# A change to a kernel

A Trainium2 kernel in Tile for eight cores. Each change is traced through the code before it is run; then its result is given, and at the end why.

## The inputs

From the reference program:

~~~python
D_MODEL = 1024
BATCH = 1
SEQ = 256
DEPTH = 2
GRID_W = 64
HEAD_DIM = 64
RMS_EPS = 1e-6
NEG_INF = -1e30
Q_BLOCK = 128
A_HEADS = 4
NA_ROWS_MAX = 8
NA_COLS = 16
B_HEADS = 4
DILATED_BRANCHES = ((128, 1), (512, 4), (2048, 16))
C_HEADS = 8
C_KV_HEADS = 2
ROPE_THETA = 10000.0
A_W = A_HEADS * HEAD_DIM
B_W = B_HEADS * HEAD_DIM
C_W = C_HEADS * HEAD_DIM
C_KV_W = C_KV_HEADS * HEAD_DIM
MIX_W = A_W + B_W + C_W
IN_SPLITS = (A_W, A_W, A_W, B_W, B_W, B_W, C_W, C_KV_W, C_KV_W)
IN_COLS = sum(IN_SPLITS)
N_GROUPS = 4
EXPERTS_PER_GROUP = 8
N_EXPERTS = N_GROUPS * EXPERTS_PER_GROUP
TOP_K_IN_GROUP = 2
D_EXPERT = 512
MOE_BLOCK = 256
kernel_name = "hybrid_na_dilated_gqa_hiermoe_encoder"
_drawn_inputs = setup_float32
def setup_float32(seed: int = 0) -> dict:
    key = jax.random.key(0)
    ks = jax.random.split(key, 16)
    f32 = jnp.float32
    nrm = jax.random.normal
    return {
        "x": nrm(ks[0], (BATCH, SEQ, D_MODEL), f32),
        "norm1_g": 1.0 + 0.05 * nrm(ks[1], (DEPTH, D_MODEL), f32),
        "w_in": nrm(ks[2], (DEPTH, D_MODEL, IN_COLS), f32) * D_MODEL ** -0.5,
        "qk_norm_g": 1.0 + 0.05 * nrm(ks[3], (DEPTH, 3, 2, HEAD_DIM), f32),
        "na_rpb": 0.1 * nrm(ks[4], (DEPTH, A_HEADS, 2 * NA_ROWS_MAX - 1, 2 * NA_COLS - 1), f32),
        "mix_norm_g": 1.0 + 0.05 * nrm(ks[5], (DEPTH, MIX_W), f32),
        "w_out": nrm(ks[6], (DEPTH, MIX_W, D_MODEL), f32) * MIX_W ** -0.5,
        "norm2_g": 1.0 + 0.05 * nrm(ks[7], (DEPTH, D_MODEL), f32),
        "w_router_group": nrm(ks[8], (DEPTH, D_MODEL, N_GROUPS), f32) * D_MODEL ** -0.5,
        "b_router_group": 0.01 * nrm(ks[9], (DEPTH, N_GROUPS), f32),
        "w_router_expert": nrm(ks[10], (DEPTH, D_MODEL, N_EXPERTS), f32) * D_MODEL ** -0.5,
        "b_router_expert": 0.01 * nrm(ks[11], (DEPTH, N_EXPERTS), f32),
        "w_gate": nrm(ks[12], (DEPTH, N_EXPERTS, D_MODEL, D_EXPERT), f32) * D_MODEL ** -0.5,
        "w_up": nrm(ks[13], (DEPTH, N_EXPERTS, D_MODEL, D_EXPERT), f32) * D_MODEL ** -0.5,
        "w_down": nrm(ks[14], (DEPTH, N_EXPERTS, D_EXPERT, D_MODEL), f32) * D_EXPERT ** -0.5,
    }
def setup_float32(seed=0):
    import zlib
    import numpy as np
    out = dict(_drawn_inputs(seed))
    spreads = {}
    factors = {'b_router_group': 5.938, 'b_router_expert': 3.823}
    for name, (base, spread) in spreads.items():
        noise = np.random.default_rng([zlib.crc32(name.encode()), seed]).standard_normal(out[name].shape)
        drawn = base * np.exp(spread * noise) if base else spread * noise
        out[name] = jnp.asarray(drawn.astype(out[name].dtype))
    for name, factor in factors.items():
        out[name] = (out[name] * factor).astype(out[name].dtype)
    return out
def setup_inputs():
    return {k: jnp.asarray(v).astype(jnp.bfloat16) for k, v in setup_float32(0).items()}
~~~

## The kernel

This version passes the check below. Parts that the changes do not touch are left out, as marked.

~~~python
import contextlib
import ml_dtypes
import numpy as np
import concourse.bass as bass
import concourse.tile as tile
from concourse import mybir
BF = mybir.dt.bfloat16
F32 = mybir.dt.float32
I32 = mybir.dt.int32
U32 = mybir.dt.uint32
ALU = mybir.AluOpType
ACT = mybir.ActivationFunctionType
X = mybir.AxisListType.X
XY = mybir.AxisListType.XY
ALLC = ("core_a", "core_b", "hbm")
ENG4 = (mybir.EngineType.PE, mybir.EngineType.Activation, mybir.EngineType.DVE, mybir.EngineType.Pool)
PUMP = ((12, 8, 35, 1), (2, 13, 7, 99))
W1 = (21, 0)
PAD = (14, 0)
GROUPS = [list(range(8))]
EPS = 1e-6
CAP = 96
def input_shard_spec():
    return {
        "x": (None, None, ALLC),
        "norm1_g": (None, ALLC),
        "norm2_g": (None, ALLC),
        "w_out": (None, None, ALLC),
        "w_router_group": (None, ALLC, None),
        "w_router_expert": (None, ALLC, None),
        "w_gate": (None, ALLC, None, None),
        "w_up": (None, ALLC, None, None),
        "w_down": (None, ALLC, None, None),
    }
def _pack(cols, dt):
    off, out, o = {}, [], 0
    for k, v in cols.items():
        off[k] = (o, v.shape[1])
        o += v.shape[1]
        out.append(np.broadcast_to(v, (128, v.shape[1])))
    return np.concatenate(out, 1).astype(dt), off
def _const_f32():
    p = np.arange(128)
    cols = {}
    n_freq = 16
    inv = 10000.0 ** (-np.arange(n_freq) / n_freq)
    cos = np.zeros((128, 2, 2, 2, 16))
    sin = np.zeros((128, 2, 2, 2, 16))
    for j in range(2):
        t = 128 * j + p
        for ax, pos in enumerate((t // 64, t % 64)):
            ang = pos[:, None].astype(np.float32) * inv[None].astype(np.float32)
            cos[:, j, ax, 0] = cos[:, j, ax, 1] = np.cos(ang)
            sin[:, j, ax, 0] = -np.sin(ang)
            sin[:, j, ax, 1] = np.sin(ang)
    cols["cos"] = cos.reshape(128, 128)
    cols["sin"] = sin.reshape(128, 128)
    return _pack(cols, np.float32)
def _const_bf():
    p = np.arange(128)
    cols = {}
    cols["ident"] = np.eye(128)
    cols["tri"] = (p[:, None] < p[None, :]).astype(np.float32)
    cols["ones"] = np.ones((128, 128))
    cols["iota"] = np.arange(288.0)[None]
    return _pack(cols, ml_dtypes.bfloat16)
def _core_tables():
# ... lines 68 to 70 left out
    for core in range(8):
        for j in range(2):
            q = 128 * j + p
            if core < 4:
# ... lines 75 to 78 left out
                b = np.where(ok, 0.0, -1e30)
            else:
                h = core - 4
                slope = 2.0 ** (-8.0 * (h + 1) / 4)
# ... lines 83 to 90 left out
    for core in range(4):
        for hh in range(2):
            for u in range(64):
                flip[core, 64 * hh + 63 - u, 64 * hh + u] = 1.0
    full = np.concatenate([tabs.reshape(8, 128, 1024), flip], 2).astype(ml_dtypes.bfloat16)
    iot = np.zeros((8, 128, 8), np.uint32)
# ... lines 97 to 100 left out
def kernel(tc, ins, outs):
# ... lines 102 to 110 left out
    with contextlib.ExitStack() as ctx:
        const = ctx.enter_context(tc.sbuf_pool(name="const", bufs=1))
        wexp = ctx.enter_context(tc.sbuf_pool(name="wexp", bufs=5))
        wattn = ctx.enter_context(tc.sbuf_pool(name="wattn", bufs=2))
        ex = ctx.enter_context(tc.sbuf_pool(name="ex", bufs=1))
        sb = ctx.enter_context(tc.sbuf_pool(name="sb", bufs=1))
        sm = ctx.enter_context(tc.sbuf_pool(name="sm", bufs=1))
        psm = ctx.enter_context(tc.psum_pool(name="psm", bufs=4))
        psg = ctx.enter_context(tc.psum_pool(name="psg", bufs=1))
        pst = ctx.enter_context(tc.psum_pool(name="pst", bufs=2))
        gub = [psg.tile([128, 512], F32, name=f"gub{i}") for i in range(2)]
        for g in gub:
            nc.vector.memset(g[:], 0.0)
        def mmt(shape, dt=F32, name="mmt"):
            return psm.tile(shape, dt, tag="mm", name=name)
        def tt(shape, dt=F32, name="tt"):
            return pst.tile(shape, dt, tag="t", name=name)
        cf = const.tile([128, cf_np.shape[1]], F32, name="cf")
        cb = const.tile([128, cb_np.shape[1]], BF, name="cb")
        def CF(k):
            o, n = cf_off[k]
            return cf[:, o:o + n]
        def CB(k):
            o, n = cb_off[k]
            return cb[:, o:o + n]
        ident = CB("ident")
        xin = const.tile([128, 2, 128], BF, name="xin")
# ... lines 138 to 140 left out
        gnb = const.tile([128, 4], BF, name="gnb")
# ... lines 142 to 146 left out
        def after(i, name):
            tc.add_manual_dep(i.ins, name, mybir.DependencyInfo(mybir.DependencyClass.Sync, mybir.DependencyReason.DATA), reason="pace")
        def small(out, in_):
            small_q.append((out, in_))
        last = [None]
        def flush(n=99):
            for o, i_ in small_q[:n]:
                last[0] = nc.sync.dma_start(out=o, in_=i_)
            del small_q[:n]
        def bulk(out, in_, pace=True):
            i = nc.sync.dma_start(out=out, in_=in_)
            if gate[0] is not None:
                after(i, gate[0])
                gate[0] = None
            if pace and len(bulk_q) >= depth[0]:
                after(i, bulk_q[-depth[0]].ins.name)
            bulk_q.append(i)
            flush(1)
        win_t, wout_t, gqk_t, rp_t, wr_t, rb_t, g2_t = [], [], [], [], [], [], []
        def load_win(l):
            win = wattn.tile([128, 8, 384], BF, name="win", bufs=1)
            win_t.append(win)
            w = ins["w_in"][l].rearrange("(k p) n -> p k n", p=128)
            ab = (pid // 4) * 768 + (pid % 4) * 64
            starts = [ab, pid * 64 + 1536, ab + 256, (pid // 4) * 64 + 2048, ab + 512, (pid // 4) * 64 + 2176]
            for i, s in enumerate(starts):
                bulk(win[:, :, 64 * i:64 * i + 64], w[:, :, bass.ds(s, 64)], pace=l > 0)
                yield
        def load_small(l):
            gq = wattn.tile([128, 4, 64], BF, name="gq")
# ... lines 177 to 180 left out
            rp = wattn.tile([128, 2, 256], BF, name="rp")
            for r in range(4):
                off = l * 1860 + (pid % 4) * 465 + ((7 - r) * 31 + 15 - 63)
                a = bass.AP(tensor=ins["na_rpb"], offset=off, ap=[[1, 64], [31, 4], [1, 64]])
                hh = r % 2
                small(rp[64 * hh:64 * hh + 64, r // 2, :].rearrange("p (a b) -> p a b", a=4), a)
            rp_t.append(rp)
        def load_small2(l):
            wrb = wattn.tile([128, 36], BF, name="wrb")
# ... lines 190 to 192 left out
            rbb = wattn.tile([128, 40], BF, name="rbb")
# ... lines 194 to 197 left out
            g2 = wattn.tile([128, 128], BF, name="g2")
            small(g2[:], ins["norm2_g"][l:l + 1, :].broadcast_to([128, 128]))
            g2_t.append(g2)
        def load_wout(l):
            wo = wattn.tile([128, 8, 128], BF, name="wo")
            wout_t.append(wo)
            for s in range(2):
                bulk(wo[64 * s:64 * s + 64, :, :], ins["w_out"][l, 512 * s:512 * s + 512, :].rearrange("(r d) n -> d r n", d=64))
                yield
        wts = [[[None] * 3 for _ in range(4)] for _ in range(2)]
        def load_w(l, e, kind, halves=False):
            name = ("wg", "wu", "wd")[kind]
            dst = wexp.tile([128, 4, 1024] if kind == 2 else [128, 8, 512], BF, name=name)
            wts[l][e][kind] = dst
            kk = dst.shape[1]
            v = ins[("w_gate", "w_up", "w_down")[kind]][l, e].rearrange("(k p) n -> p k n", p=128)
            for hh in range(4):
                ks, ns = slice(hh * kk // 4, (hh + 1) * kk // 4), slice(None)
                if halves:
                    ks, ns = slice(2 * (hh % 2), 2 * (hh % 2) + 2), slice(512 * (hh // 2), 512 * (hh // 2) + 512)
                bulk(dst[:, ks, ns], v[:, ks, ns])
                yield
        def stream():
            yield from load_wout(0)
            load_small2(0)
            for e in range(4):
                for kind in range(2):
                    yield from load_w(0, e, kind)
            for _ in zip(*[load_w(0, e, 2, True) for e in range(4)]):
                for _ in range(4):
                    yield
# ... lines 229 to 234 left out
            for e in range(1, 4):
                for kind in range(2):
                    yield from load_w(1, e, kind)
            for _ in zip(*[load_w(1, e, 2, True) for e in range(1, 4)]):
                for _ in range(3):
                    yield
        pieces = stream()
        def pump(n, ins_=None, d=5):
            depth[0] = d
            if ins_ is not None:
                gate[0] = ins_.ins.name
            for _ in range(n):
                if next(pieces, pieces) is pieces:
                    assert not small_q
                    break
        tab = const.tile([128, 1152], BF, name="tab")
        flip = tab[:, 1024:1152]
        iot = const.tile([128, 8], U32, name="iot")
        mg = const.tile([128, 2], BF, name="mg")
# ... lines 254 to 273 left out
        small(iot[:], iot_d[bass.ds(pid, 1)].rearrange("o p a -> (o p) a"))
        pump(PUMP[0][0])
        rel = const.tile([128, 1], F32, name="rel")
        blk = const.tile([128, 2], F32, name="blk")
# ... lines 278 to 280 left out
        nhalf = const.tile([128, 8], F32, name="nhalf")
        nc.vector.memset(nhalf[:], -0.5)
        gn = const.tile([128, 4], F32, name="gn")
        mgf = const.tile([128, 2], F32, name="mgf")
        hTall = ex.tile([128, 8, 256], BF, name="hTall")
        OTall = ex.tile([128, 8, 256], BF, name="OTall")
        h2all = ex.tile([128, 8, 256], BF, name="h2all")
        yrc = [ex.tile([128, 8, 128], BF, name=f"yrc{j}") for j in range(2)]
        lga = [ex.tile([128, 8, 82], F32, name="lga")] * 2
        s1a = [ex.tile([128, 9, 2], F32, name=f"s1a{l}") for l in range(2)]
        for l in range(2):
            nc.vector.memset(s1a[l][:, 8], EPS)
        s2a = [ex.tile([128, 8, 4], F32, name=f"s2a{l}") for l in range(2)]
# ... lines 294 to 297 left out
        AG = "R p f -> S p R f"
        x2 = sb.tile([128, 2, 128], F32, name="x2")
        neg1 = const.tile([128, 2], F32, name="neg1")
        nc.vector.memset(neg1[:], -1.0)
        eps2 = const.tile([128, 2, 2], F32, name="eps2")
        nc.vector.memset(eps2[:, :, 0], EPS / 4)
        nc.vector.memset(eps2[:, :, 1], EPS / 8)
        with tc.collective(replica_groups=GROUPS, shared_outs=[t[:] for t in shared] + [t[:, 0:8] for t in s1a] + hTj + OTj, sems=23) as cc, \
                tc.manual_schedule(engines={*ENG4, mybir.EngineType.SP}):
            sems = cc.sems
            def send(dst, src, sem):
                cc.remote_dma_broadcast_einops(dst, src, remote_sem=sem, repeat=AG)
            def recv(dst, sem):
                cc.wait_inc(sem, 16, acquire=[dst])
            def powm(r, v, shape):
                nh = nhalf[:, 0:int(np.prod(shape[1:]))]
                if len(shape) == 3:
                    nh = nh.rearrange("p (a b) -> p a b", a=shape[1])
                nc.gpsimd.tensor_tensor(r, v, nh, ALU.pow)
            def warm(n, early=False):
                src = xin[:].rearrange("p a b -> p (a b)") if early else cb[:, 0:384]
                for _ in range(n):
                    nc.tensor.matmul(gub[0][:, 0:src.shape[1]], lhsT=ident, rhs=src, start=True, stop=True)
            iw = sb.tile([128, 2, 136], BF, name="iw")
            identf = sb.tile([128, 128], F32, name="identf")
# ... lines 323 to 325 left out
            def gain_tables(l, engs):
                eng = engs[0]
                gq = gqk_t[l]
                gtab = sb.tile([128, 2, 4, 64], F32, name="gtab")
                gsin = sb.tile([128, 2, 2, 64], F32, name="gsin")
                gs = sb.tile([128, 4, 64], F32, name="gs")
                eng.tensor_scalar(gs[:, 0:2, :], gq[:, 0:2, :], 0.125, None, ALU.mult)
                eng.tensor_copy(gs[:, 2:4, :], gq[:, 2:4, :])
                gc = gs[:, 1:4:2, :]
                gv = gc.rearrange("p q (a s f) -> p q a s f", a=2, s=2)
                for j in range(2):
                    eng = engs[j]
                    eng.tensor_copy(gtab[:, j, 0:4:2, :], gs[:, 0:4:2, :])
                    eng.tensor_tensor(gtab[:, j, 1:4:2, :], gc,
                                            CF("cos")[:, 64 * j:64 * j + 64].unsqueeze(1).broadcast_to([128, 2, 64]), ALU.mult)
                    sv = CF("sin")[:, 64 * j:64 * j + 64].rearrange("p (a s f) -> p a s f", a=2, s=2)
                    ov = gsin[:, j].rearrange("p q (a s f) -> p q a s f", a=2, s=2)
                    for s in range(2):
                        eng.tensor_tensor(ov[:, :, :, s, :], gv[:, :, :, 1 - s, :],
                                                sv[:, :, s, :].unsqueeze(1).broadcast_to([128, 2, 2, 16]), ALU.mult)
                tabs.append((gtab, gsin))
            x1T = None
            for l in range(2):
                S = sems[10 * l:10 * l + 10]
                xgT = sb.tile([128, 256], BF, name="xgT")
                ss1 = sm.tile([128, 2], F32, name="ss1")
                if l == 0:
# ... lines 353 to 357 left out
                    for j in range(2):
                        js = slice(128 * j, 128 * j + 128)
                        nc.vector.tensor_scalar(xgT[:, js], pxf[:, js], gn[:, 0:1], None, ALU.mult)
                        send(hTj[j], xgT[:, js], S[8 * j])
                    nc.gpsimd.tensor_copy(x2[:], xin[:])
                else:
                    for j in range(2):
                        recv(yrc[j][:], Sp[6 + j])
                        js = slice(128 * j, 128 * j + 128)
                        if j == 0:
                            pxs = sm.tile([128, 128], F32, name="pxs", tag="junk")
                            nc.vector.tensor_reduce(pxs[:], yrc[0][:].rearrange("p r t -> p t r"), X, ALU.add)
                        else:
                            pxs = mmt([128, 128], name="px")
                            for R in range(8):
                                nc.tensor.matmul(pxs[:], lhsT=ident, rhs=yrc[1][:, R, :], start=(R == 0), stop=(R == 7))
                        i = nc.vector.scalar_tensor_tensor(xgT[:, js], pxs[:], gn[:, 1:2], x1gT[:, js], ALU.mult, ALU.add)
                        send(hTj[j], xgT[:, js], S[8 * j])
                    pump(PUMP[1][0], i, 2)
                    x2 = sb.tile([128, 2, 128], F32, name="x2")
                    for j in range(2):
# ... lines 379 to 382 left out
                for j in range(2):
                    jk1 = sm.tile([128, 128], F32, name="jk1", tag="junk")
                    nc.scalar.activation(jk1[:], (x2 if l else xin)[:, j], ACT.Square, scale=1.0 / 32, accum_out=ss1[:, j:j + 1])
                send(s1a[l][:, 0:8], ss1[:], S[1])
                if l:
                    pump(PUMP[1][1], nc.gpsimd.memset(rel[:], 0.0))
                warm(W1[l], l == 0)
                pps, sqs = [], []
                for j in range(2):
                    recv(hTj[j], S[8 * j])
                    pp = mmt([128, 256], name="proj")
                    for R in range(8):
                        nc.tensor.matmul(pp[:], lhsT=hTj[j][:, R, :], rhs=win_t[l][:, R, 0:256],
# ... lines 396 to 398 left out
                for j in range(2):
                    for R in range(8):
                        nc.tensor.matmul(pv_[:, j], lhsT=hTj[j][:, R, :], rhs=win_t[l][:, R, 256:384],
                                         start=(R == 0), stop=(R == 7))
                sca = [mmt([128, 256], name=f"scA{j}") for j in range(2)]
                for j in range(2):
                    nc.tensor.matmul(sca[j][:], lhsT=ident, rhs=tab[:, 256 * j:256 * j + 256], start=True, stop=False)
# ... lines 406 to 409 left out
                v1 = sm.tile([128, 2], F32, name="v1")
                ev1 = sm.tile([128, 2], F32, name="ev1")
                i = nc.vector.tensor_reduce(v1[:], s1a[l][:].rearrange("p r j -> p j r"), X, ALU.add)
                nc.vector.tensor_scalar(ev1[:], v1[:], EPS, None, ALU.mult)
                r1 = sm.tile([128, 2], F32, name="r1")
                powm(r1[:], v1[:], [128, 2])
# ... lines 416 to 418 left out
                qkT = sb.tile([128, 2, 2, 128], BF, name="qkT")
                V = sb.tile([128, 2, 128], BF, name="V")
                r4s, uns = [], []
                def norm_a(j):
                    sq = sm.tile([128, 4, 64], F32, name="sqp", tag="s1k", bufs=4)
                    nc.scalar.activation(sq[:].rearrange("p a b -> p (a b)"), pps[j][:, 0:256], ACT.Square)
                    ss4 = sm.tile([128, 4], F32, name="ss4", bufs=2)
                    nc.vector.tensor_reduce(ss4[:], sq[:], X, ALU.add)
                    r4 = sm.tile([128, 4], F32, name="r4", bufs=2)
                    r4v = sm.tile([128, 4], F32, name="r4v", bufs=2)
                    nc.vector.tensor_scalar(r4v[:], ss4[:], 1.0 / 64, ev1[:, j:j + 1], ALU.mult, ALU.add)
                    powm(r4[:], r4v[:], [128, 4])
                    r4s.append(r4)
                def rope(j):
                    un = sm.tile([128, 4, 64], F32, name="un", tag="s1k", bufs=4)
                    ppv = pps[j][:, 0:256].rearrange("p (i d) -> p i d", i=4)
                    nc.vector.tensor_tensor(un[:], ppv, gtab[:, j], ALU.mult)
                    cs = sm.tile([128, 2, 64], F32, name="cs", bufs=2)
                    pv = ppv[:, 1:4:2, :].rearrange("p q (a s f) -> p q a s f", a=2, s=2)
                    csv = cs[:].rearrange("p q (a s f) -> p q a s f", a=2, s=2)
                    gsv = gsin[:, j].rearrange("p q (a s f) -> p q a s f", a=2, s=2)
                    for s in range(2):
                        nc.vector.tensor_tensor(csv[:, :, :, s, :], pv[:, :, :, 1 - s, :], gsv[:, :, :, s, :], ALU.mult)
                    uns.append((un, cs))
                def rope_add(j):
                    un, cs = uns[j]
                    nc.vector.tensor_tensor(un[:, 1:4:2, :], un[:, 1:4:2, :], cs[:], ALU.add)
                def norm_b(j):
                    qk = sm.tile([128, 4, 64], BF, name="qk", bufs=2)
                    nc.vector.tensor_tensor(qk[:], uns[j][0][:], r4s[j][:].unsqueeze(2).broadcast_to([128, 4, 64]), ALU.mult)
                    pq = tt([128, 2, 128], BF, name="pq")
                    for i in range(2):
                        nc.tensor.transpose(pq[:, i, :], qk[:].rearrange("p a b -> p (a b)")[:, 128 * i:128 * i + 128], ident)
                    return pq
# ... lines 453 to 458 left out
                for j in range(2):
                    nc.scalar.activation(V[:, j, :], pv_[:, j], ACT.Copy, scale=r1[:, j:j + 1])
                pq = norm_b(0)
                nc.scalar.copy(qkT[:, :, 0, :], pq[:])
# ... lines 463 to 467 left out
                warm(2)
                scc = [mmt([128, 256], name=f"scC{j}") for j in range(2)]
                sc = [sca[0][:], sca[1][:], scc[0][:], scc[1][:]]
                for s in range(2):
# ... lines 472 to 475 left out
                nm = sm.tile([128, 4], F32, name="nm")
                lsum = sm.tile([128, 4], F32, name="lsum")
                rl = sm.tile([128, 4], F32, name="rl")
                PP = sb.tile([128, 2048], BF, name="PP", tag="A4")
                P = PP[:, 0:1024].rearrange("p (a b) -> p a b", a=4)
                PT = PP[:, 1024:2048].rearrange("p (a b c) -> p a b c", a=4, b=2)
# ... lines 482 to 487 left out
                OT = sb.tile([128, 256], BF, name="OT")
                sqo = sb.tile([128, 256], F32, name="sq1")
                ptps, ops = [], []
                for j in range(2):
                    ptp = tt([128, 2, 2, 128], BF, name="ptp")
                    for s in range(2):
                        i = 2 * s + j
                        if i:
                            nc.vector.reciprocal(rl[:, i:i + 1], lsum[:, i:i + 1])
                        nc.vector.tensor_scalar(P[:, i, :], P[:, i, :], rl[:, i:i + 1], None, ALU.mult)
                        for jk in range(2):
                            nc.tensor.transpose(ptp[:, s, jk, :], P[:, i, 128 * jk:128 * jk + 128], ident)
# ... lines 500 to 502 left out
                for j in range(2):
                    op = mmt([128, 128], name=f"op{j}")
                    for s in range(2):
                        for jk in range(2):
# ... lines 507 to 511 left out
                for j in range(2):
                    nc.scalar.activation(OT[:, 128 * j:128 * j + 128], ops[j][:], ACT.Copy, scale=mgf[:, l:l + 1])
                    send(OTj[j], OT[:, 128 * j:128 * j + 128], S[2 + 7 * j])
                for j in range(2):
# ... lines 516 to 520 left out
                sso = sm.tile([128, 4], F32, name="sso")
                i = nc.vector.tensor_tensor(sso[:].rearrange("p (a b) -> p a b", a=2), pso[:], eps2[:], ALU.add)
                send(s2a[l][:], sso[:], S[3])
                pump(PUMP[l][l + 1], i)
                if l == 0:
                    nc.gpsimd.tensor_copy(gn[:, 2:4], gnb[:, 2:4])
                wrg = sm.tile([128, 40], F32, name="wrg")
                nc.gpsimd.memset(wrg[:], 0.0)
                nc.gpsimd.tensor_scalar(wrg[:, 0:4], wr_t[l][:, 0:4], gn[:, 2 + l:3 + l], None, ALU.mult)
                nc.gpsimd.tensor_scalar(wrg[:, 8:40], wr_t[l][:, 4:36], gn[:, 2 + l:3 + l], None, ALU.mult)
                warm(8)
                accab = mmt([128, 2, 2, 128], name="accab")
                accc = mmt([128, 2, 128], name="accc")
                for j in range(2):
                    recv(OTj[j], S[2 + 7 * j])
# ... lines 536 to 542 left out
                gv_ = sm.tile([128, 2, 3], F32, name="gv")
# ... lines 544 to 547 left out
                rg = sm.tile([128, 2, 3], F32, name="rg")
                for j in range(2):
                    powm(rg[:, j], gv_[:, j], [128, 3])
                x1 = sb.tile([128, 2, 128], F32, name="x1")
                ta = sm.tile([128, 2, 128], F32, name="ta", tag="s1k", bufs=4)
                tb = sm.tile([128, 2, 128], F32, name="tb", tag="s1k", bufs=4)
                tcc = sm.tile([128, 2, 128], F32, name="tcc", tag="s1k", bufs=4)
                h2u = sb.tile([128, 2, 128], BF, name="h2u")
                lgp = sm.tile([128, 2, 41], F32, name="lgp")
                junk = sm.tile([128, 128], F32, name="junk")
                px1 = tt([128, 256], name="px1")
                x1T = sb.tile([128, 256], F32, name="x1T")
                for j in range(2):
                    nc.scalar.activation(tcc[:, j], accc[:, j], ACT.Copy, scale=rg[:, j, 2:3])
                def x1_a(j):
                    nc.vector.scalar_tensor_tensor(ta[:, j], accab[:, j, 0], rg[:, j, 0:1], x2[:, j], ALU.mult, ALU.add)
                def x1_b(j):
                    nc.vector.scalar_tensor_tensor(tb[:, j], accab[:, j, 1], rg[:, j, 1:2], ta[:, j], ALU.mult, ALU.add)
                def x1_c(j):
                    nc.vector.tensor_tensor(x1[:, j], tcc[:, j], tb[:, j], ALU.add)
# ... lines 568 to 572 left out
                x1_c(1)
                nc.vector.tensor_tensor(h2u[:], x1[:], g2_t[l][:].unsqueeze(1).broadcast_to([128, 2, 128]), ALU.mult)
                pl = tt([128, 2, 40], name="pl")
                for j in range(2):
                    nc.tensor.transpose(px1[:, 128 * j:128 * j + 128], x1[:, j], identf[:])
                    nc.scalar.copy(x1T[:, 128 * j:128 * j + 128], px1[:, 128 * j:128 * j + 128])
                    nc.scalar.activation(junk[:], x1[:, j], ACT.Square, scale=1.0 / 32, accum_out=lgp[:, j, 40:41])
                for j in range(2):
                    nc.tensor.matmul(pl[:, j, :], lhsT=x1T[:, 128 * j:128 * j + 128], rhs=wrg[:], start=True, stop=True)
# ... lines 582 to 588 left out
                v2 = sm.tile([128, 2], F32, name="v2")
                i = nc.vector.tensor_reduce(v2[:], lgv[:, :, 40, :], X, ALU.add)
                pump(PUMP[l][l + 2], i, 5)
                r2 = sm.tile([128, 2], F32, name="r2")
                powm(r2[:], v2[:], [128, 2])
                lgs = sm.tile([128, 2, 40], F32, name="lgs")
                nc.vector.tensor_reduce(lgs[:], lgv[:, :, 0:40, :], X, ALU.add)
                recv(h2all[:], S[4])
                h2nt = sb.tile([128, 2048], BF, name="h2n", tag="A4")
                h2n = h2nt[:].rearrange("p (j r c) -> p j r c", j=2, r=8)
                for j in range(2):
                    nc.scalar.activation(h2n[:, j], h2all[:, :, 128 * j:128 * j + 128], ACT.Copy, scale=r2[:, j:j + 1])
                lg = sm.tile([128, 2, 40], F32, name="lg")
                for j in range(2):
                    nc.vector.scalar_tensor_tensor(lg[:, j], lgs[:, j], r2[:, j:j + 1], rb_t[l][:], ALU.mult, ALU.add)
                g8v = sm.tile([128, 2, 8], F32, name="g8v")
                g8i = sm.tile([128, 2, 8], U32, name="g8i")
# ... lines 606 to 609 left out
                pen = sm.tile([128, 2, 4], F32, name="pen")
                nc.vector.tensor_tensor(pen[:], iot[:, 4:8].unsqueeze(1).broadcast_to([128, 2, 4]),
                                        g8i[:, :, 0:1].broadcast_to([128, 2, 4]), ALU.not_equal)
                em = sm.tile([128, 2, 4, 8], F32, name="em")
                nc.vector.scalar_tensor_tensor(em[:], pen[:].unsqueeze(3).broadcast_to([128, 2, 4, 8]), -1e30,
                                               lg[:, :, 8:40].rearrange("p j (a b) -> p j a b", a=4), ALU.mult, ALU.add)
                emf = em[:].rearrange("p j a b -> p j (a b)")
                e8v = sm.tile([128, 2, 8], F32, name="e8v")
                e8i = sm.tile([128, 2, 8], U32, name="e8i")
# ... lines 619 to 622 left out
                eq = sm.tile([128, 2, 2, 4], F32, name="eq")
                nc.vector.tensor_tensor(eq[:], iot[:, 0:4].unsqueeze(1).unsqueeze(1).broadcast_to([128, 2, 2, 4]),
                                        e8i[:, :, 0:2].unsqueeze(3).broadcast_to([128, 2, 2, 4]), ALU.is_equal)
                M = sm.tile([128, 2, 4], BF, name="M")
                nc.vector.tensor_tensor(M[:], eq[:, :, 0], eq[:, :, 1], ALU.add)
                Mn = sm.tile([128, 2, 4], BF, name="Mn")
                nc.vector.tensor_scalar(Mn[:], M[:], 1.0, 1024.0, ALU.subtract, ALU.mult)
                pr = tt([128, 3, 4], name="pr")
                for j in range(2):
# ... lines 632 to 638 left out
                rk = sb.tile([128, 3, 4], F32, name="rk")
                nc.vector.tensor_copy(rk[:], pr[:])
                cnt = sb.tile([128, 8], I32, name="cnt")
                def onehot(dst, es, o, w):
                    n = len(range(4)[es])
                    nc.vector.tensor_tensor(dst, CB("iota")[:, o:o + w].unsqueeze(1).unsqueeze(1).broadcast_to([128, 2, n, w]),
                                            rk[:, 0:2, es].unsqueeze(3).broadcast_to([128, 2, n, w]), ALU.is_equal)
                O1 = sb.tile([128, 2, 4 * CAP], BF, name="O1")
                O1m = O1[:, :, 0:256].rearrange("p j (e c) -> p j e c", e=4)
                O1o = O1[:, :, 256:384].rearrange("p j (e c) -> p j e c", e=4)
                onehot(O1m[:, :, 0:2, :], slice(0, 2), 0, 64)
                nc.vector.tensor_reduce(cnt[:, 4:5], rk[:, 2, :], X, ALU.max)
                onehot(O1o[:], slice(0, 4), 64, 32)
                nc.vector.tensor_scalar(cnt[:, 5:6], cnt[:, 4:5], 64, CAP, ALU.max, ALU.min)
                onehot(O1m[:, :, 2:4, :], slice(2, 4), 0, 64)
                ngm = sm.tile([128, 2], F32, name="ngm")
                nc.gpsimd.tensor_scalar(ngm[:], g8v[:, :, 0], -1.0, None, ALU.mult)
                dl = sm.tile([128, 2], F32, name="dl")
                nc.gpsimd.tensor_tensor(dl[:], e8v[:, :, 1], e8v[:, :, 0], ALU.subtract)
                gex = sm.tile([128, 2, 4], F32, name="gex")
                gsum = sm.tile([128, 2], F32, name="gsum")
                for j in range(2):
                    nc.scalar.activation(gex[:, j], lg[:, j, 0:4], ACT.Exp, bias=ngm[:, j:j + 1], accum_out=gsum[:, j:j + 1])
                ed = sm.tile([128, 2], F32, name="ed")
                nc.scalar.activation(ed[:], dl[:], ACT.Exp)
                den = sm.tile([128, 2], F32, name="den")
                nc.gpsimd.tensor_scalar(den[:], ed[:], 2.0, 2.0, ALU.mult, ALU.add)
                nc.gpsimd.tensor_tensor(den[:], den[:], gsum[:], ALU.mult)
                ww = sm.tile([128, 2, 2], F32, name="ww")
                nc.gpsimd.tensor_tensor(ww[:, :, 0], den[:], neg1[:], ALU.pow)
                nc.gpsimd.tensor_tensor(ww[:, :, 1], ww[:, :, 0], ed[:], ALU.mult)
                wq = sm.tile([128, 2, 2, 4], F32, name="wq")
                nc.gpsimd.tensor_tensor(wq[:], eq[:], ww[:].unsqueeze(3).broadcast_to([128, 2, 2, 4]), ALU.mult)
                W = sb.tile([128, 2, 4], F32, name="W")
                nc.gpsimd.tensor_tensor(W[:], wq[:, :, 0], wq[:, :, 1], ALU.add)
                Whl = iw[:, :, 128:136].rearrange("p j (e h) -> p j e h", e=4)
                nc.gpsimd.tensor_copy(Whl[:, :, :, 0], W[:])
                nc.gpsimd.tensor_tensor(Whl[:, :, :, 1], W[:], Whl[:, :, :, 0], ALU.subtract)
                nc.gpsimd.tensor_copy(cnt[:, 0:4], rk[:, 2, :])
                if l == 0:
                    x1gT = sb.tile([128, 256], F32, name="x1gT", tag="sq1")
                    nc.gpsimd.tensor_scalar(x1gT[:], x1T[:], gn[:, 1:2], None, ALU.mult)
                def gather(pgx, ov, h):
                    for R in range(4 * h, 4 * h + 4):
                        for j in range(2):
                            nc.tensor.matmul(pgx[:, R - 4 * h, :], lhsT=h2n[:, j, R, :], rhs=ov(j),
                                             start=(j == 0), stop=(j == 1))
                def gate_up(e, xg, w, hb):
                    wg, wu, _ = wts[l][e]
                    hh = sm.tile([128, 4, w], BF, name=f"hh{w}", bufs=hb)
                    for half_ in range(2):
                        gu = gub[half_][:, 0:4 * CAP].rearrange("p (a b c) -> p a b c", a=2, b=2)
                        for gi, wt in enumerate((wg, wu)):
                            for f2 in range(2):
                                ft = 2 * half_ + f2
                                for k in range(8):
                                    lw = wt[:, k, 128 * ft:128 * ft + 128]
                                    if w == CAP:
                                        nc.tensor.matmul(gu[:, gi, f2, :].shape_from_register(shp), lhsT=lw,
                                                         rhs=xg[:, k, :].shape_from_register(shp), start=(k == 0), stop=(k == 7))
                                    else:
                                        nc.tensor.matmul(gu[:, gi, f2, 0:w], lhsT=lw, rhs=xg[:, k, :], start=(k == 0), stop=(k == 7))
                        th = sm.tile([128, 2, CAP], F32, name="th", bufs=2)
                        nc.scalar.activation(th[:, :, 0:w], gu[:, 0, :, 0:w], ACT.Tanh, scale=0.5)
                        sg = sm.tile([128, 2, CAP], F32, name="sg", bufs=2)
                        nc.vector.scalar_tensor_tensor(sg[:, :, 0:w], th[:, :, 0:w], 1.0, gu[:, 0, :, 0:w], ALU.add, ALU.mult)
                        nc.vector.tensor_tensor(hh[:, 2 * half_:2 * half_ + 2, :], sg[:, :, 0:w], gu[:, 1, :, 0:w], ALU.mult)
                    return hh
                def down(e, hh, ws):
                    wd = wts[l][e][2]
                    py = tt([128, 512], name="py")
                    for ft in range(4):
                        for n in range(2):
                            nc.tensor.matmul(py[64 * n:64 * n + 64, :], lhsT=hh[:, ft, 0:64], rhs=wd[:, ft, 512 * n:512 * n + 512],
                                             start=(ft == 0), stop=(ft == 3), skip_group_check=True)
                    yb = sm.tile([128, 512], BF, name="yb", tag="ybq", bufs=6)
                    nc.scalar.activation(yb[:], py[:], ACT.Copy, scale=ws)
                    return yb
                xga = sb.tile([128, 32 * CAP], BF, name="xga", tag="B6")
                xgv = xga[:].rearrange("p (e r c) -> p e r c", e=4, r=8)
                xgs = [xgv[:, e] for e in range(4)]
                def gather_s(o, es, cs):
                    for h in range(2):
                        pgx = mmt([128, 4, 128], name="pgx")
                        gather(pgx, lambda j: O1[:, j, o:o + 128], h)
                        src = pgx[:].rearrange("p r (e c) -> p e r c", c=cs.stop - cs.start)
                        dst = xgv[:, es, 4 * h:4 * h + 4, cs]
                        if h == 0:
                            nc.vector.tensor_copy(dst, src)
                        else:
                            nc.scalar.copy(dst, src)
                gather_s(0, slice(0, 2), slice(0, 64))
                n_max = nc.tensor.value_load(cnt[0:1, 5:6], min_val=64, max_val=CAP)
                shp = nc.tensor.shape_register(l)
                mv = nc.tensor.move_shape([shp], [[(1, n_max)]])
                gather_s(256, slice(0, 4), slice(64, CAP))
                gather_s(128, slice(2, 4), slice(0, 64))
                Sc = sb.tile([128, 3, 2, 128], BF, name="Sc")
                Ws = sb.tile([128, 3], F32, name="Ws")
                def slots(q):
                    psx = mmt([128, 2, 136], name="psx")
                    for j in range(2):
                        nc.tensor.matmul(psx[:, j, :], lhsT=O1[:, j, 128 * q:128 * q + 128], rhs=iw[:, j, :], start=True, stop=True)
                    nc.scalar.copy(Sc[:, q], psx[:, :, 0:128])
                    w, e0 = (64, 2 * q) if q < 2 else (32, 0)
                    for i in range(128 // w):
                        nc.vector.tensor_reduce(Ws[w * i:w * i + w, q:q + 1], psx[w * i:w * i + w, :, 128 + 2 * (e0 + i):130 + 2 * (e0 + i)], XY, ALU.add)
                hhs = [gate_up(0, xgs[0], CAP, 4)]
                slots(0)
                hhs.append(gate_up(1, xgs[1], CAP, 4))
                slots(1)
                def down_mm(q, n, py, fts):
                    w, e0, o = (64, 2 * q, 0) if q < 2 else (32, 0, 64)
                    for ft in fts:
                        for i in range(128 // w):
                            nc.tensor.matmul(py[w * i:w * i + w, :], lhsT=hhs[e0 + i][:, ft, o:o + w],
                                             rhs=wts[l][e0 + i][2][:, ft, 512 * n:512 * n + 512],
                                             start=(ft == 0), stop=(ft == 3), skip_group_check=True)
                def down_ev(q, n, py):
                    yb = sm.tile([128, 512], BF, name="ybq", bufs=6)
                    if n == 0:
                        nc.scalar.activation(yb[:], py[:], ACT.Copy, scale=Ws[:, q:q + 1])
                    else:
                        nc.vector.tensor_scalar(yb[:], py[:], Ws[:, q:q + 1], None, ALU.mult)
                    return yb
                def down_q(q, n, py):
                    down_mm(q, n, py, range(4))
                    return down_ev(q, n, py)
                def scat(q, n, yb, start, stop, js=(0, 1)):
                    if l == 0:
                        for b in range(4):
                            nc.tensor.matmul(ys[2 * n + b // 2][:, 256 * (b % 2):256 * (b % 2) + 256], lhsT=yb[:, 128 * b:128 * b + 128],
                                             rhs=Sc[:, q].rearrange("p j t -> p (j t)"), start=start and b % 2 == 0, stop=stop,
                                             skip_group_check=True)
                        return
                    for j in js:
                        nc.tensor.matmul(ys[2 * j + n][:], lhsT=Sc[:, q, j, :], rhs=yb[:], start=start, stop=stop)
                hhs.append(gate_up(2, xgs[2], CAP, 4))
                slots(2)
                hhs.append(gate_up(3, xgs[3], CAP, 4))
                if l == 0:
                    yq = {}
                    ys = [mmt([128, 512], name=f"ys{i}") for i in range(4)]
                    for n in range(2):
                        pys = [tt([128, 512], name="py"), tt([128, 512], name="py"), gub[n]]
                        for fh in range(2):
                            for q in range(3):
# ... lines 786 to 788 left out
                        for q in range(3):
                            yb = sm.tile([128, 512], BF, name="ybq", bufs=6)
                            if q != 1:
                                nc.scalar.activation(yb[:], pys[q][:], ACT.Copy, scale=Ws[:, q:q + 1])
                            else:
                                nc.vector.tensor_scalar(yb[:], pys[q][:], Ws[:, q:q + 1], None, ALU.mult)
                            yq[q, n] = yb
                    for q in range(3):
                        scat(q, 1, yq[q, 1], q == 0, q == 2)
                else:
                    ys = [mmt([128, 512], name=f"ys{i}") for i in range(4)]
                    yq = {}
                    for n in range(2):
                        for q in range(3):
                            py = tt([128, 512], name="py") if q < 2 else gub[n]
                            down_mm(q, n, py, range(4))
                            yb = sm.tile([128, 512], BF, name="ybq", bufs=6)
                            if q != 1:
                                nc.scalar.activation(yb[:], py[:], ACT.Copy, scale=Ws[:, q:q + 1])
                            else:
                                nc.vector.tensor_scalar(yb[:], py[:], Ws[:, q:q + 1], None, ALU.mult)
                            yq[q, n] = yb
                            if n and q == 0:
# ... lines 812 to 817 left out
                def extra(e, b):
                    Ox = sm.tile([128, 2, 1, 64], BF, name="Ox")
                    onehot(Ox[:], slice(e, e + 1), CAP + 64 * b, 64)
                    xg = sm.tile([128, 8, 64], BF, name="xgx", tag="s1k", bufs=4)
                    for h in range(2):
                        pgx = tt([128, 4, 64], name="pgxx")
                        gather(pgx, lambda j: Ox[:, j, 0, :], h)
                        nc.vector.tensor_copy(xg[:, 4 * h:4 * h + 4, :], pgx[:])
                    hh = gate_up(e, xg, 64, 1)
                    psx = tt([128, 2, 128], BF, name="psxx")
                    Scx = sm.tile([128, 2, 128], BF, name="Scx")
# ... lines 829 to 837 left out
                    Wx = sm.tile([128, 1], F32, name="Wx")
                    nc.vector.tensor_reduce(Wx[:], psw[:], X, ALU.add)
                    yb = down(e, hh, Wx[:])
                    if l == 0:
                        for b in range(8):
# ... lines 843 to 851 left out
                mx = nc.values_load(cnt[0:1, 4:5], engines=ENG4, min_val=0, max_val=256)
                with tc.If(mx > CAP, preferred_fallthrough_block=False):
                    warm(PAD[l])
                    for e in range(4):
                        ce = nc.values_load(cnt[0:1, e:e + 1], engines=ENG4, min_val=0, max_val=256)
                        with tc.If(ce > CAP, preferred_fallthrough_block=False):
                            extra(e, 0)
                            with tc.If(ce > CAP + 64, preferred_fallthrough_block=False):
                                extra(e, 1)
                                extra(e, 2)
                yTt = sb.tile([128, 32 * CAP], BF, name="yT", tag="B6")
                yT = yTt[:, 0:2048].rearrange("p (j s c) -> p j s c", s=8, j=2)
                for j in range(2):
                    if l == 0:
                        for i in range(4):
                            src = ys[i][:].rearrange("p (s t) -> p s t", s=2)[:, :, 128 * j:128 * j + 128]
                            if i < 2:
                                nc.vector.tensor_copy(yT[:, j, 2 * i:2 * i + 2, :], src)
                            else:
                                nc.scalar.copy(yT[:, j, 2 * i:2 * i + 2, :], src)
                    else:
                        nc.vector.tensor_copy(yT[:, j, 0:4, :], ys[2 * j][:].rearrange("p (s c) -> p s c", s=4))
                        nc.scalar.copy(yT[:, j, 4:8, :], ys[2 * j + 1][:].rearrange("p (s c) -> p s c", s=4))
# ... lines 875 to 877 left out
                if l == 0:
                    pump(PUMP[0][3], nc.gpsimd.memset(rel[:], 0.0))
                    gain_tables(1, (nc.gpsimd, nc.gpsimd))
                else:
                    ob = sb.tile([128, 2, 128], BF, name="ob")
                    recv(yrc[0][:], S[6])
                    po = sm.tile([128, 128], F32, name="po", tag="junk")
# ... lines 885 to 887 left out
                    pA = sm.tile([128, 2, 128], F32, name="pA", tag="s1k", bufs=4)
                    pB = sm.tile([128, 128], F32, name="pB", tag="s1k", bufs=4)
# ... lines 890 to 892 left out
                    po = sm.tile([128, 128], F32, name="po", tag="junk")
# ... lines 894 to 901 left out
                    for h in range(2):
                        hs = slice(64 * h, 64 * h + 64)
                        recv(oall[1][hs], sems[21 + h])
                        eng = nc.scalar if h == 0 else nc.sync
                        eng.dma_start(out=out[0, 128 + 64 * h:192 + 64 * h, :].rearrange("p (r c) -> p r c", r=8), in_=oall[1][hs])
~~~

## The check

Each version is built for the chip and then run in the instruction-level simulator with its race detector on. The run must end, and the outputs must be finite and agree with the reference within bounds. A version can fail by a data race, a semaphore race, a deadlock, NaN or inf, wrong values, a read of memory that it has not written, or a refusal by the build. The simulator fills memory that was never written with NaN and refuses most reads of bytes that still belong to an earlier tile. Tile gives a tile its slot at its first write; tiles of one tag take their slots in the order in which the code first writes them, while other ready work may be reordered; a deadlock over slots is found when the kernel is built.

## Change 1, to the kernel above

~~~diff
--- before.py
+++ after.py
@@ -14,7 +14,7 @@
 XY = mybir.AxisListType.XY
 ALLC = ("core_a", "core_b", "hbm")
 ENG4 = (mybir.EngineType.PE, mybir.EngineType.Activation, mybir.EngineType.DVE, mybir.EngineType.Pool)
-PUMP = ((12, 8, 35, 1), (2, 13, 7, 99))
+PUMP = ((11, 8, 36, 1), (2, 13, 7, 99))
 W1 = (21, 0)
 PAD = (14, 0)
 GROUPS = [list(range(8))]
@@ -687,7 +687,8 @@
                     wg, wu, _ = wts[l][e]
                     hh = sm.tile([128, 4, w], BF, name=f"hh{w}", bufs=hb)
                     for half_ in range(2):
-                        gu = gub[half_][:, 0:4 * CAP].rearrange("p (a b c) -> p a b c", a=2, b=2)
+                        gt = mmt([128, 512], name="gu") if w == CAP else gub[half_]
+                        gu = gt[:, 0:4 * CAP].rearrange("p (a b c) -> p a b c", a=2, b=2)
                         for gi, wt in enumerate((wg, wu)):
                             for f2 in range(2):
                                 ft = 2 * half_ + f2
~~~

### Trace

1. The diff, hunk by hunk.
 - `PUMP` row 0 goes from `(12, 8, 35, 1)` to `(11, 8, 36, 1)`. It moves one piece of `stream()` from the first pump to the third, and with it a `bulk` DMA and the `flush(1)` it carries.
 - `gate_up` takes `gt = mmt([128, 512], name="gu")` when `w == CAP`, otherwise `gub[half_]`. This touches pool `psm`, tag `mm`, 4 slots of one 2 KiB bank each. The view `gu` is still columns 0:384 as (2, 2, 96).

2. Pump totals. Before, the cumulative counts for layer 0 are 12, 20, 55, 56; after, 11, 19, 55, 56. `load_wout(0)` yields 2, so 11 pieces end one piece into `wg` of expert 1, and 19 end inside `wu` of expert 1. All 32 gate/up pieces and 16 down pieces of layer 0 end at piece 50, inside the third pump, before `gate_up` is written. One queued small load may slip past a pump. `load_small`, `load_small2`, `stream` and lines 254 to 273 are partly left out, so the small queue cannot be counted; no finding rests on it.

3. PSUM space. `psm` 4 + `psg` 2 + `pst` 2 = 8 banks, unchanged. A [128, 512] F32 tile is 2048 bytes, exactly one bank.

4. Can the extra `mm` tiles deadlock over slots? Write order: six `pgx` tiles (two per `gather_s`), then two `gu` for expert 0, `psx`, two `gu`, `psx`, two `gu`, `psx`, two `gu`, then four `ys`. Each `pgx` is released by its copy, each `psx` by `nc.scalar.copy(Sc[:, q], ...)` and the `Ws` reductions, each `gu` by Tanh and the two vector operations. None of those waits on a later `mm` tile. `extra` calls `gate_up(e, xg, 64, 1)`, which stays on `gub` while the four `ys` are live. No cycle appears.

5. Does the third `py`, `gub[n]`, still have valid contents? `down_mm` covers it with four 32-row blocks (`w = 32`, i = 0..3), each 512 columns, before the eviction reads it. That closes.

6. Which bytes of the new `gu` are written? For `w == CAP` the output is `gu[:, gi, f2, :].shape_from_register(shp)`, and `shp` is loaded by `move_shape([shp], [[(1, n_max)]])`. `n_max` comes from `cnt[0:1, 5:6]`, which is `max(count, 64)` then `min(…, 96)`. So each matmul writes columns 0:`n_max` of its 96-column block.

7. What is `n_max` for these inputs? 256 tokens choose one of 4 groups and 2 of 8 experts, about 16 tokens per expert; the scaled biases are only about 0.06 and 0.04 in spread against logits near unit spread. A count of 96 on every core is not credible; a value of 64 is expected. Then the written columns of the bank are 0:64, 96:160, 192:256 and 288:352. Columns 64:96, 160:192, 256:288 and 352:384 receive nothing, for any k from 0 to 7: `start=True` at k = 0 clears has_written bits over the bank but not data, as the Trainium skill's PSUM page says.

8. Who reads them? `nc.scalar.activation(th[:, :, 0:w], gu[:, 0, :, 0:w], ACT.Tanh, scale=0.5)` with `w = 96` reads columns 0:192, including 64:96 and 160:192. The two vector operations read `gu[:, 0]` and `gu[:, 1]` at the full 96 as well.

9. Did something else initialise those columns? Before the change, `for g in gub: nc.vector.memset(g[:], 0.0)` wrote both whole banks under those same long-lived tiles, so the unused columns were always owned, finite data. The new tile has no memset. Its slot was last held by another `mm` tile such as `pgx`, which filled all 512 columns. The unwritten ranges therefore still belong to that tile.

10. Would the leftovers have been harmless? `hh[:, ft, 64:96]` goes into `down_mm` for q = 2, where empty slots get a zero `Ws`. Finite leftovers could vanish there, but the read in step 8 comes first and is refused. NaN is less likely as first symptom, because that read is refused first.

11. Weighing. The pump move and slot order show no fault in the printed lines. The dynamic-width write followed by a fixed 96-column read is certain for any `n_max` below 96, at the first Tanh of expert 0 in layer 0. The forecast is a refused read of another tile's bytes.

Verdict before the run: it reads memory that it has not written, or goes out of bounds (chance of passing: 4 in 100).

### Result

The version read memory that it had not written, or went out of bounds.

~~~text
concourse.bass_interp.WorkerFailure: Worker process crashed during simulation: 1 (exit code 1), 2 (exit code 1), 3 (exit code 1), 4 (exit code 1), 5 (exit code 1), 6 (exit code 1), 7 (exit code 1), 8 (exit code 1)
Worker 1 raised RuntimeError: Attempt to read data for psum tensor gu_795 (id: 29) accessed memory that's potentially conflicting with
- pgx_752 (line 125, id: 25)
(The other workers' errors are in this exception's `raised`, and on stderr.)
~~~

## Trying a fix

Steps 6, 8 and 9 found it: `gu_795` is the new `mm` tile, and `pgx_752`, allocated at line 125 in `mmt`, still owns the unwritten columns. Each such `gu` needs its 384 read columns written before the matmuls, as `gub` had; only this allocation lacks that.

~~~diff
--- before.py
+++ after.py
@@ -689,4 +689,6 @@
                     for half_ in range(2):
                         gt = mmt([128, 512], name="gu") if w == CAP else gub[half_]
+                        if w == CAP:
+                            nc.vector.memset(gt[:, 0:4 * CAP], 0.0)
                         gu = gt[:, 0:4 * CAP].rearrange("p (a b c) -> p a b c", a=2, b=2)
                         for gi, wt in enumerate((wg, wu)):
~~~

The memset takes the slot and covers columns 0:384, so the fixed 96-column reads find zeros wherever `n_max` falls short; columns 384:512 are never read. Matmuls with `start=True` still overwrite their own columns. PSUM stays at 8 banks, and each memset waits only for `mm` readers written earlier, so no slot cycle arises. A small load displaced by the pump move, resting on left-out lines, is the remaining risk, though the run already got past layer 0's routing. Chance of passing: 90 in 100.

The patched version passed the check.

The run confirms that writing columns 0:384 before the matmuls removes the refused read; nothing was run on a chip. The patch cures the fault and keeps the rotating tiles. It gives up an overlap: in code order each memset follows the previous half's last vector operation, so those matmuls wait for it. Columns 64:CAP of each block would suffice. The forecast's small-load risk was a guess at left-out lines, and no run tested the `PUMP` hunk alone.

## Why change 1 failed

The deciding rule is the check's: most reads of bytes that still belong to an earlier tile are refused, and this one was. Before the change, `nc.vector.memset(g[:], 0.0)` on the long-lived `gub` tiles protected these lines.

By the code a chip would give the right result (not run): the `pgx` tiles filled every `mm` bank with finite data over 512 columns, and the later tiles write only finite values over it. The stale part of `hh` lands only in empty slots, whose `Ws` and `Sc` are zero.

The trace in hindsight. The forecast was right, by the right cause. Steps 6, 8 and 9 decided it.

Step 2 is false where it says 19 pieces "end inside `wu` of expert 1". Two `wout` pieces, eight for expert 0 and eight for expert 1 make 18, so the 19th is the first `wg` piece of expert 2. The finding does not use it. Step 1 is also inexact where it moves one piece "from the first pump to the third": piece 12 goes from the first pump to the second and piece 20 from the second to the third; only the counts shift by one.

Step 5 relies, in layer 0, on left-out lines inside the `for q in range(3)` loop. Step 7's expected 64 is an estimate from the input spreads; the failure shows only that `n_max` was below 96 on the worker quoted. The patched version passed with the `PUMP` hunk in place, so that hunk hid no second fault.

To carry over. When a persistent, pre-cleared PSUM tile is replaced by a rotating one, compare the columns the matmuls write (here set by a register) with the fixed columns that later instructions read, and find the memset that used to cover the difference.
